# A change to a kernel

A Trainium2 kernel in Tile for eight cores. Each change is traced through the code before it is run; then its result is given, and at the end why.

## The inputs

From the reference program:

~~~python
D_MODEL = 1024
BATCH = 1
SEQ = 1024
DEPTH = 1
HEAD_DIM = 64
N_HEADS_DIL = 8
N_HEADS_FOX = 8
D_DIL = N_HEADS_DIL * HEAD_DIM
D_FOX = N_HEADS_FOX * HEAD_DIM
D_MIX = D_DIL + D_FOX
D_IN = 3 * D_DIL + 3 * D_FOX + N_HEADS_FOX
DILATED_BRANCHES = ((128, 1), (512, 4), (2048, 16))
SEG = 128
BLOCK_Q = 128
N_BUCKETS = 32
MAX_DISTANCE = 2048
N_GROUPS = 4
EXPERTS_PER_GROUP = 8
N_EXPERTS = N_GROUPS * EXPERTS_PER_GROUP
TOP_K_IN_GROUP = 2
D_EXPERT = 256
EPS = 1e-6
SCALE = HEAD_DIM ** -0.5
NEG_INF = -1e30
kernel_name = "hymba_dilated_fox_hmoe_layer"
_drawn_inputs = setup_float32
def setup_float32(seed: int = 0) -> dict:
    key = jax.random.key(0)
    ks = jax.random.split(key, 20)
    f32 = jnp.float32
    nrm = lambda k, shape, s: jax.random.normal(k, shape, f32) * s
    return {
        "x": nrm(ks[0], (BATCH, SEQ, D_MODEL), 1.0),
        "w_in": nrm(ks[1], (DEPTH, D_MODEL, D_IN), D_MODEL ** -0.5),
        "b_forget": 2.0 + nrm(ks[2], (DEPTH, N_HEADS_FOX), 0.5),
        "attn_norm": 1.0 + nrm(ks[3], (DEPTH, D_MODEL), 0.02),
        "out_norm_dil": 1.0 + nrm(ks[4], (DEPTH, D_DIL), 0.02),
        "out_norm_fox": 1.0 + nrm(ks[5], (DEPTH, D_FOX), 0.02),
        "w_out": nrm(ks[6], (DEPTH, D_MIX, D_MODEL), D_MIX ** -0.5),
        "ffn_norm": 1.0 + nrm(ks[7], (DEPTH, D_MODEL), 0.02),
        "w_router_group": nrm(ks[8], (DEPTH, D_MODEL, N_GROUPS), D_MODEL ** -0.5),
        "b_router_group": nrm(ks[9], (DEPTH, N_GROUPS), 0.01),
        "w_router_expert": nrm(ks[10], (DEPTH, D_MODEL, N_EXPERTS), D_MODEL ** -0.5),
        "b_router_expert": nrm(ks[11], (DEPTH, N_EXPERTS), 0.01),
        "w_expert_gate": nrm(ks[12], (DEPTH, N_EXPERTS, D_MODEL, D_EXPERT), D_MODEL ** -0.5),
        "w_expert_up": nrm(ks[13], (DEPTH, N_EXPERTS, D_MODEL, D_EXPERT), D_MODEL ** -0.5),
        "w_expert_down": nrm(ks[14], (DEPTH, N_EXPERTS, D_EXPERT, D_MODEL), D_EXPERT ** -0.5),
        "rel_bias": nrm(ks[15], (N_BUCKETS, N_HEADS_DIL), 0.5),
        "final_norm": 1.0 + nrm(ks[16], (D_MODEL,), 0.02),
    }
def setup_float32(seed=0):
    import zlib
    import numpy as np
    out = dict(_drawn_inputs(seed))
    spreads = {}
    factors = {'out_norm_dil': 3.134,
     'out_norm_fox': 3.173,
     'ffn_norm': 2.757,
     'b_router_group': 6.914,
     'b_router_expert': 4.002,
     'final_norm': 2.867}
    for name, (base, spread) in spreads.items():
        noise = np.random.default_rng([zlib.crc32(name.encode()), seed]).standard_normal(out[name].shape)
        drawn = base * np.exp(spread * noise) if base else spread * noise
        out[name] = __import__('jax').numpy.asarray(drawn.astype(out[name].dtype))
    for name, factor in factors.items():
        out[name] = (out[name] * factor).astype(out[name].dtype)
    return out
def setup_inputs():
    return {k: jnp.asarray(v).astype(jnp.bfloat16) for k, v in setup_float32(0).items()}
~~~

## The kernel

This version passes the check below. Parts that the changes do not touch are left out, as marked.

~~~python
import math
import numpy as np
import ml_dtypes
import concourse.bass as bass
from concourse import mybir
dt = mybir.dt
ALU = mybir.AluOpType
ACT = mybir.ActivationFunctionType
AX = mybir.AxisListType
BF, F16, F32, U32 = dt.bfloat16, dt.float16, dt.float32, dt.uint32
ALL = ("core_a", "core_b", "hbm")
GROUPS = [list(range(8))]
DBG = None
def input_shard_spec():
    return {
        "w_expert_gate": (None, ALL, None, None),
        "w_expert_up": (None, ALL, None, None),
        "w_expert_down": (None, ALL, None, None),
    }
def _bucket_tables():
    d = np.arange(-127, 1025)
    dc = np.maximum(d, 1).astype(np.float32)
    large = 16 + (np.log(dc / np.float32(16)) / np.float32(math.log(2048 / 16)) * np.float32(16)).astype(np.int32)
    bucket = np.where(d < 16, np.maximum(d, 0), np.minimum(large, 31))
    onehot = np.zeros((32, 1152), np.float32)
    onehot[bucket, np.arange(1152)] = 1.0
    onehot[:, d < 0] = 0.0
    cnt = ((d <= 128).astype(int) + ((d % 4 == 0) & (d <= 512)) + (d % 16 == 0)).astype(np.float64)
    logc = np.where((d >= 0) & (cnt > 0), np.log(np.maximum(cnt, 1)), -1e30).astype(np.float32)
    return onehot, logc[None, :]
def kernel(tc, ins, outs):
    nc = tc.nc
    pid = nc.partition_id()
    V, A, G, PE, SP = nc.vector, nc.scalar, nc.gpsimd, nc.tensor, nc.sync
    bf = ml_dtypes.bfloat16
    def dbg(name, ap):
        if DBG is not None and name in DBG:
            SP.dma_start(out=DBG[name], in_=ap)
# ... lines 39 to 43 left out
    iota_np = np.tile(np.arange(128, dtype=np.float32)[None, :], (128, 1))
# ... lines 45 to 57 left out
    with (
        tc.sbuf_pool(name="per", bufs=1) as per,
        tc.tile_pool(name="dram", bufs=1, space=bass.MemoryType.DRAM) as dram,
    ):
        def P(shape, dtype, name, bufs=1):
            return per.tile(shape, dtype, name=name, tag=name, bufs=bufs)
# ... lines 64 to 67 left out
        def T(shape, dtype, name, bufs=1):
            return a.tile(shape, dtype, name=name, tag=name, bufs=bufs)
# ... lines 70 to 73 left out
        def load_w(eng, i, k0=0, k1=8):
            eng.dma_start(
                out=wraw[:, k0:k1, i * 64 : (i + 1) * 64],
                in_=w_in[0, k0 * 128 : k1 * 128, bass.ds(pid * 64 + offs[i], 64)].rearrange("(k p) c -> p k c", p=128),
            )
        def load_xT(hf, k0, nk):
            SP.dma_start_transpose(
                out=xT[:, k0 : k0 + nk, hf * 512 : (hf + 1) * 512],
                in_=x_in[0, hf * 512 : (hf + 1) * 512, k0 * 128 : (k0 + nk) * 128],
            )
# ... lines 84 to 99 left out
        SP.dma_start(out=cbf[:], in_=cbf_d[:, :])
        load_xT(0, 6, 2)
        SP.dma_start(out=xo[:], in_=x_in[0, bass.ds(pid * 128, 128), :])
# ... lines 103 to 105 left out
        SP.dma_start(out=oh[:], in_=oh_d[:, :])
        SP.dma_start(out=lc[:], in_=lc_d[:, :])
# ... lines 108 to 113 left out
        SP.dma_start(out=ch[:], in_=ch_d[:, :])
        ident, striu, onesb, mN = (cbf[:, i * 128 : (i + 1) * 128] for i in range(4))
        identf, ntriuf, nonesf = (P([128, 128], F32, n) for n in ("identf", "ntriuf", "nonesf"))
        padrow = P([128, 1], F32, "padrow")
        iota, valsc, identh = ch[:, 0:128], ch[:, 128:224], ch[:, 224:352]
        QH, QL, KH, KL = (P([128, 1024], BF, n) for n in ("QH", "QL", "KH", "KL"))
        VR, VL = P([128, 8, 128], F16, "VR"), P([128, 8, 128], F16, "VL")
        W = P([128, 1024], F32, "W")
        NB = P([128, 1024], F32, "NB")
# ... lines 123 to 126 left out
        nhalf = P([128, 8], F32, "nhalf")
        G.memset(nhalf[:], -0.5)
        bv = dram.tile([1, 1152], F32, name="bv", tag="bv")
        Y = [dram.tile([1152, 512], BF, name=f"Y{c}", tag=f"Y{c}") for c in range(2)]
        H2 = dram.tile([1024, 1024], BF, name="H2", tag="H2")
        whi = T([128, 8, 385], BF, "whi")
        wlo = T([128, 8, 385], BF, "wlo")
        an = T([128, 8], F32, "an")
        V.tensor_copy(an[:], anb[:])
        def wprep(c0, c1, eng):
            for k in range(8):
                A.activation(out=whi[:, k, c0:c1], in_=wraw[:, k, c0:c1], func=ACT.Copy, scale=an[:, k : k + 1])
                eng.scalar_tensor_tensor(out=wlo[:, k, c0:c1], in0=wraw[:, k, c0:c1], scalar=an[:, k : k + 1], in1=whi[:, k, c0:c1], op0=ALU.mult, op1=ALU.subtract)
        rown = T([128, 2], F32, "rown")
        rrow = T([128, 128], F32, "rrow")
# ... lines 142 to 156 left out
        def acc():
            return pss.tile([128, 512], F32, name="s", tag="s")
        def bank(pool, name):
            return pool.tile([128, 512], F32, name=name, tag=name)
        def token_rstd():
# ... lines 162 to 169 left out
            with tc.collective(replica_groups=GROUPS, shared_outs=[rbc[:], rstd[:]], sems=2) as cc:
                i0 = cc.remote_dma_broadcast_einops(rbc[:], rrow[:], remote_sem=cc.sems[0], repeat="R p c -> S p R c")
                i1 = cc.remote_dma_broadcast_einops(rstd[:], rown[:, 1:2], remote_sem=cc.sems[1], repeat="R p c -> S p R c")
                cc.wait_inc(cc.sems[0], i0, acquire=[rbc[:]])
                cc.wait_inc(cc.sems[1], i1, acquire=[rstd[:]])
            V.scalar_tensor_tensor(out=ntriuf[:], in0=striu, scalar=-1.0, in1=ident, op0=ALU.mult, op1=ALU.subtract)
            G.memset(nonesf[:], -1.0)
        def qkproj(hf):
            sl = slice(hf * 512, (hf + 1) * 512)
            pp = [acc(), acc()]
            for k in range(8):
                for c in range(2):
                    for j, w in enumerate([whi, wlo]):
                        PE.matmul(pp[c][:], w[:, k, c * 128 : (c + 1) * 128], xT[:, k, sl], start=(k == 0 and j == 0), stop=(k == 7 and j == 1))
            return pp
        def qkout(hf, pp):
            sl = slice(hf * 512, (hf + 1) * 512)
            rb_ = rbc[:, hf * 4 : hf * 4 + 4].rearrange("p r c -> p (r c)")
            t32 = [T([128, 512], F32, f"t32{c}") for c in range(2)]
            for c in range(2):
                V.scalar_tensor_tensor(out=t32[c][:], in0=pp[c][:], scalar=0.125 if c == 0 else 1.0, in1=rb_, op0=ALU.mult, op1=ALU.mult)
            for c, H in enumerate([QH, KH]):
                A.copy(H[:, sl], t32[c][:])
            for c, (H, L) in enumerate([(QH, QL), (KH, KL)]):
                (V if hf == 0 else G).tensor_tensor(out=L[:, sl], in0=t32[c][:], in1=H[:, sl], op=ALU.subtract)
        def vproj(tp):
            ps = pspt.tile([128, 2, 256], F32, name="pt", tag="pt")
            for u in range(2):
                t = tp * 2 + u
                for k in range(8):
                    for j, w in enumerate([whi, wlo]):
                        PE.matmul(ps[:, u, 0:129], xT[:, k, t * 128 : (t + 1) * 128], w[:, k, 256:385], start=(k == 0 and j == 0), stop=(k == 7 and j == 1))
            return ps
        def vout(tp, ps):
            for u in range(2):
                t = tp * 2 + u
                A.activation(out=VR[:, t, :], in_=ps[:, u, 0:128], func=ACT.Copy, scale=rstd[:, t, 0:1])
                V.scalar_tensor_tensor(out=VL[:, t, :], in0=ps[:, u, 0:128], scalar=rstd[:, t, 0:1], in1=VR[:, t, :], op0=ALU.mult, op1=ALU.subtract)
            V.tensor_tensor(out=zf[:, tp * 2 : tp * 2 + 2], in0=ps[:, :, 128], in1=rstd[:, tp * 2 : tp * 2 + 2, 0], op=ALU.mult)
        def fgate(hf):
            sl = slice(hf * 4, hf * 4 + 4)
            z = zf[:, sl]
            V.tensor_scalar(out=z, in0=z, scalar1=bfo[:, 0:1], scalar2=None, op0=ALU.add)
            za = T([128, 4], F32, "za", bufs=2)
            V.scalar_tensor_tensor(out=za[:], in0=z, scalar=-1.0, in1=z, op0=ALU.mult, op1=ALU.max)
            yield
            A.activation(out=za[:], in_=za[:], func=ACT.Exp, scale=-1.0)
            A.activation(out=za[:], in_=za[:], func=ACT.Ln, bias=1.0)
            yield
            V.scalar_tensor_tensor(out=lf[:, sl], in0=z, scalar=0.0, in1=za[:], op0=ALU.min, op1=ALU.subtract)
            yield
            pr = acc()
            ts_ = osum(1)[:, 7, 0:4]
            PE.matmul(ts_, nonesf[:], lf[:, sl], start=True, stop=True)
            for tt in range(4):
                PE.matmul(pr[:, tt * 128 : (tt + 1) * 128], lf[:, hf * 4 + tt : hf * 4 + tt + 1].broadcast_to([128, 128]), ntriuf[:], start=True, stop=True)
            yield
            V.tensor_tensor_scan(out=inc[:, sl], data0=one4[:], data1=ts_, initial=0.0 if hf == 0 else inc[:, 3:4], op0=ALU.mult, op1=ALU.add)
            V.tensor_tensor(out=exc[:, sl], in0=inc[:, sl], in1=ts_, op=ALU.subtract)
            yield
            for tt in range(4):
                t = hf * 4 + tt
                A.activation(out=NB[:, t * 128 : (t + 1) * 128], in_=pr[:, tt * 128 : (tt + 1) * 128], func=ACT.Identity, bias=exc[:, t : t + 1])
            yield
        def biasvec():
            bvs = T([1, 1152], F32, "bvs")
            for c0 in range(0, 1152, 384):
                pb = bank(pso, "o")
                PE.matmul(pb[0:1, 0:384], rb[:], oh[:, c0 : c0 + 384], start=True, stop=True)
                V.tensor_tensor(out=bvs[:, c0 : c0 + 384], in0=pb[0:1, 0:384], in1=lc[:, c0 : c0 + 384], op=ALU.add)
            SP.dma_start(out=bv[:, :], in_=bvs[:])
            SP.dma_start(out=W[:], in_=bass.AP(bv.tensor, bv.offset, [[1, 128], [1, 1024]]))
        STEPS = [
            [(0, 0)], [(0, 1)], [(0, 2), (1, 0)], [(0, 7), (1, 1)], [(0, 6), (1, 2)],
            [(0, 5), (1, 7)], [(0, 4), (1, 6)], [(0, 3), (1, 5)], [(1, 4)], [(1, 3)],
        ]
        def osum(h):
            if h not in opsum:
                opsum[h] = pso.tile([128, 8, 64], F32, name="o", tag="o")
            return opsum[h]
        bank_of, t_of, p_of, pt_of, ps_of, opsum = {}, {}, {}, {}, {}, {}
        def chunk(I, ci):
            n = (I + 1) * 128
            return (ci * 512, min(512, n - ci * 512)) if ci * 512 < n else None
        def s_mm(k, ci):
            work = [(h, I, chunk(I, ci)) for h, I in STEPS[k] if chunk(I, ci)]
            for h, I, _ in work:
                bank_of[h, I, ci] = acc()
            for j, (q_, k_) in enumerate([(QH, KH), (QL, KH), (QH, KL)]):
                for h, I, (c0, w) in work:
                    r = slice(h * 64, h * 64 + 64)
                    last = h == 1 and c0 + w == (I + 1) * 128
                    PE.matmul(bank_of[h, I, ci][:, 0:w], q_[r, I * 128 : (I + 1) * 128], k_[r, c0 : c0 + w], start=(j == 0), stop=(j == 2 and not last))
            for h, I, (c0, w) in work:
                if h == 1 and c0 + w == (I + 1) * 128:
                    PE.matmul(bank_of[h, I, ci][:, w - 128 : w], ident, mN, start=False, stop=True)
        def s_max(k, ci):
            for h, I in STEPS[k]:
                if not chunk(I, ci):
                    continue
                c0, w = chunk(I, ci)
                if ci == 0:
                    t_of[h, I] = at.tile([128, 1024], F32, name=f"t{h}", tag=f"t{h}", bufs=2)
                xlo = I * 128 + 127 - (c0 + w - 1)
                b_ = W[:, xlo : xlo + w][:, ::-1] if h == 0 else NB[:, c0 : c0 + w]
                V.tensor_tensor_reduce(
                    out=t_of[h, I][:, c0 : c0 + w], in0=bank_of[h, I, ci][:, 0:w], in1=b_, scale=-1.0,
                    scalar=3e38 if ci == 0 else md[:, h, I, 0:1], op0=ALU.add, op1=ALU.min,
                    accum_out=md[:, h, I, ci : ci + 1],
                )
        def s_exp(k):
            for h, I in STEPS[k]:
                n, ci = (I + 1) * 128, 1 if I >= 4 else 0
                p = p_of[h, I] = at.tile([128, 1024], F16, name=f"p{h}", tag=f"p{h}", bufs=3)
                A.activation(out=p[:, 0:n], in_=t_of[h, I][:, 0:n], func=ACT.Exp, scale=-1.0, bias=md[:, h, I, ci : ci + 1], accum_out=den[:, h, I : I + 1])
        def p_tr(h, I):
            pt = pt_of[h, I] = pspt.tile([128, 8, 128], F16, name="pt", tag="pt")
            for J in range(I + 1):
                PE.transpose(pt[:, J, :], p_of[h, I][:, J * 128 : (J + 1) * 128], identh)
        def p_ev(h, I):
            ps = ps_of[h, I] = at.tile([128, 8, 128], F16, name="pts", tag="pts", bufs=3)
            (A.copy if h == 1 and I >= 5 else V.tensor_copy)(ps[:, 0 : I + 1], pt_of[h, I][:, 0 : I + 1])
        def p_pv(h, I):
            o = osum(h)
            for J in range(I + 1):
                for v_ in (VR, VL):
                    PE.matmul(o[:, I, :], ps_of[h, I][:, J, :], v_[:, J, h * 64 : (h + 1) * 64], start=(J == 0 and v_ is VR), stop=(J == I and v_ is VL))
        def p_norm(h, I):
            for sl in {2: [slice(0, 3)], 5: [slice(5, 8)], 3: [slice(3, 5)]}.get(I, []):
                V.reciprocal(out=rden[:, h, sl], in_=den[:, h, sl])
                V.tensor_tensor(out=osend[h][:, sl], in0=opsum[h][:, sl], in1=rden[:, h, sl].unsqueeze(2).broadcast_to([128, sl.stop - sl.start, 64]), op=ALU.mult)
        def step(k, between=lambda i: None):
            u = STEPS[k]
            nx = k + 2 if k + 2 < len(STEPS) else None
            p_tr(*u[0])
            if nx:
                s_mm(nx, 0)
            p_ev(*u[0])
            between(0)
            if len(u) > 1:
                p_tr(*u[1])
            if nx:
                s_max(nx, 0)
            p_pv(*u[0])
            if nx:
                s_mm(nx, 1)
            if len(u) > 1:
                p_ev(*u[1])
            p_norm(*u[0])
            between(1)
            if nx:
                s_max(nx, 1)
                s_exp(nx)
            if len(u) > 1:
                p_pv(*u[1])
                p_norm(*u[1])
            between(2)
        fz = T([128, 512], BF, "fz")
        V.memset(fz[:], 0.0)
        for _ in range(14):
            fl = acc()
            PE.matmul(fl[:], fz[:, 0:128], fz[:], start=True, stop=True)
        wprep(0, 256, V)
        pp0 = qkproj(0)
# ... lines 334 to 336 left out
        g2 = P([128, 2, 4], F32, "g2")
# ... lines 338 to 341 left out
        fgb = P([128, 1024], BF, "fgb")
        SP.dma_start(out=fgb[:], in_=ins["ffn_norm"][0:1, :].partition_broadcast(128))
        ngb = P([128, 1024], BF, "ngb")
        SP.dma_start(out=ngb[:], in_=ins["final_norm"][:].unsqueeze(0).partition_broadcast(128))
        brt = P([128, 36], BF, "brt")
        SP.dma_start(out=brt[:, 0:4], in_=ins["b_router_group"][0:1, :].partition_broadcast(128))
        SP.dma_start(out=brt[:, 4:36], in_=ins["b_router_expert"][0:1, :].partition_broadcast(128))
# ... lines 349 to 355 left out
        G.tensor_tensor(out=wrf[:], in0=wr[:], in1=fgc[:].unsqueeze(2).broadcast_to([128, 8, 36]), op=ALU.mult)
        zt = P([128, 1024], BF, "zt")
# ... lines 358 to 367 left out
        wo = at.tile([128, 8, 1024], BF, name="wo", tag="wo")
        G.tensor_copy(wo[0:1, 0, 0:1], KH[0:1, 0:1])
        SP.dma_start(out=wo[:], in_=ins["w_out"][0].rearrange("(k p) c -> p k c", p=128))
# ... lines 371 to 381 left out
        vout(1, v1)
        fg0, fg1 = fgate(0), None
        next(fg0)
        next(fg0)
        s_max(1, 0)
        s_exp(1)
        v2 = vproj(2)
        next(fg0)
        next(fg0)
        vout(2, v2)
        next(fg0)
        next(fg0)
        step(0)
        v3 = vproj(3)
        fg1 = fgate(1)
        step(1, lambda i: (vout(3, v3), next(fg1), next(fg1)) if i == 1 else None)
        next(fg1)
        step(2, lambda i: next(fg1) if i < 2 else next(fg1))
        pa.__exit__(None, None, None)
        pb_ = tc.sbuf_pool(name="pb", bufs=1, reuse_waits="tile")
        b = pb_.__enter__()
        def B(shape, dtype, name, bufs=1):
            return b.tile(shape, dtype, name=name, tag=name, bufs=bufs)
        coll = tc.collective(replica_groups=GROUPS, shared_outs=[orecv[0][:], orecv[1][:]], sems=2)
        cc = coll.__enter__()
        V.tensor_scalar(out=padrow[:], in0=valsc[:, 0:1], scalar1=1024.0, scalar2=None, op0=ALU.add)
        def send_o(h):
            inc_ = cc.remote_dma_broadcast_einops(orecv[h][:], osend[h][:], remote_sem=cc.sems[h], rearrange="R p S c -> S p R c")
            cc.wait_inc(cc.sems[h], inc_, acquire=[orecv[h][:]])
        for k in range(3, 10):
            step(k, lambda i: send_o(0) if i == 1 and k == 7 else send_o(1) if i == 2 and k == 9 else None)
        coll.__exit__(None, None, None)
        x1 = B([128, 1024], F32, "x1")
        x1a = B([128, 1024], F32, "x1a")
        ssq3 = B([128, 6], F32, "ssq3")
        rst3 = B([128, 4], F32, "rst3")
        OH = [B([128, 2, 4, 128], BF, f"OH{h}") for h in range(2)]
        pos = B([128, 32], F32, "pos")
        pos2 = B([128, 32, 2], F16, "pos2")
        vals = B([128, 8, 4, 3], F16, "vals")
        x1T = B([128, 8, 128], F32, "x1T")
        def m3():
            return bank(pso, "o")
        def tp3():
            return pspt.tile([128, 4, 128], F32, name="pt", tag="pt")
        if True:
            def osplit(h):
                tp = tp3()
                of_ = orecv[h][:].rearrange("p r c -> p (r c)")
                for k in range(4):
                    PE.transpose(tp[:, k, :], of_[:, k * 128 : (k + 1) * 128], identf[:])
                for k in range(4):
                    A.activation(out=OH[h][:, 0, k, :], in_=tp[:, k, :], func=ACT.Copy, scale=g2[:, h, k : k + 1])
                    V.scalar_tensor_tensor(out=OH[h][:, 1, k, :], in0=tp[:, k, :], scalar=g2[:, h, k : k + 1], in1=OH[h][:, 0, k, :], op0=ALU.mult, op1=ALU.subtract)
            def onorm(h):
                junk3 = B([128, 8, 64], BF, "junk3", bufs=2)
                A.activation(out=junk3[:], in_=orecv[h][:], func=ACT.Square, accum_out=ssq3[:, h : h + 1])
                G.tensor_scalar(out=ssq3[:, h : h + 1], in0=ssq3[:, h : h + 1], scalar1=1.0 / 512, scalar2=eps_c, op0=ALU.mult, op1=ALU.add)
                G.tensor_tensor(out=rst3[:, h : h + 1], in0=ssq3[:, h : h + 1], in1=nhalf[:, 0:1], op=ALU.pow)
            def oproj(h, c, j):
                for k in range(4):
                    PE.matmul(yps[h][c][:], OH[h][:, j, k, :], wo[:, h * 4 + k, c * 512 : (c + 1) * 512], start=(j == 0 and k == 0), stop=(j == 1 and k == 3))
            def resid(c):
                cs = slice(c * 512, (c + 1) * 512)
                V.scalar_tensor_tensor(out=x1a[:, cs], in0=yps[0][c][:], scalar=rst3[:, 0:1], in1=xo[:, cs], op0=ALU.mult, op1=ALU.add)
            for c in range(2):
                SP.dma_start(out=Y[c][:, :].rearrange("(b p) c -> p b c", p=128), in_=zt[:, 0:512].unsqueeze(1).broadcast_to([128, 9, 512]))
            yps = [[acc(), acc()], [acc(), acc()]]
            osplit(0)
            onorm(0)
# ... lines 452 to 462 left out
            for c in range(2):
                cs = slice(c * 512, (c + 1) * 512)
                V.scalar_tensor_tensor(out=x1[:, cs], in0=yps[1][c][:], scalar=rst3[:, 1:2], in1=x1a[:, cs], op0=ALU.mult, op1=ALU.add)
                junk4 = B([128, 512], BF, "junk4", bufs=2)
                tp = tp3()
                for k in range(4):
                    PE.transpose(tp[:, k, :], x1[:, (c * 4 + k) * 128 : (c * 4 + k + 1) * 128], identf[:])
                if c == 0:
                    oproj(1, 1, 1)
                A.activation(out=junk4[:], in_=x1[:, cs], func=ACT.Square, accum_out=ssq3[:, 2 + c : 3 + c])
                A.copy(x1T[:, c * 4 : c * 4 + 4], tp[:])
                if c == 0:
                    G.tensor_scalar(out=ssq3[:, 4:5], in0=ssq3[:, 2:3], scalar1=1.0 / 1024, scalar2=eps_c, op0=ALU.mult, op1=ALU.add)
            manual.__exit__(None, None, None)
            dbg("x1", x1[:])
            V.scalar_tensor_tensor(out=ssq3[:, 5:6], in0=ssq3[:, 3:4], scalar=1.0 / 1024, in1=ssq3[:, 4:5], op0=ALU.mult, op1=ALU.add)
            G.tensor_tensor(out=rst3[:, 2:3], in0=ssq3[:, 5:6], in1=nhalf[:, 0:1], op=ALU.pow)
            u1 = B([128, 512], F32, "u1")
            V.tensor_tensor(out=u1[:], in0=x1[:, 512:1024], in1=fgb[:, 512:1024], op=ALU.mult)
            h2 = [B([128, 512], BF, f"h2{c}") for c in range(2)]
            msk = B([128, 8, 4], BF, "msk")
            cwl = B([128, 8, 4], F32, "cwl")
            coll = tc.collective(replica_groups=GROUPS, shared_outs=[H2[:, :], msk[:], cwl[:]], sems=4)
            cc = coll.__enter__()
            pl = m3()
            for k in range(8):
                PE.matmul(pl[:, 0:36], x1T[:, k, :], wrf[:, k, :], start=(k == 0), stop=(k == 7))
            lg = B([128, 36], F32, "lg")
            V.scalar_tensor_tensor(out=lg[:], in0=pl[:, 0:36], scalar=rst3[:, 2:3], in1=brt[:], op0=ALU.mult, op1=ALU.add)
            V.scalar_tensor_tensor(out=h2[0][:], in0=x1[:, 0:512], scalar=rst3[:, 2:3], in1=fgb[:, 0:512], op0=ALU.mult, op1=ALU.mult)
            A.activation(out=h2[1][:], in_=u1[:], func=ACT.Copy, scale=rst3[:, 2:3])
            inca = cc.remote_dma_broadcast_einops(H2[:, 0:512], h2[0][:], remote_sem=cc.sems[0], repeat="R p c -> S (R p) c")
            dbg("lg", lg[:])
            sc = B([128, 16], F32, "sc")
            V.reduce_max(out=sc[:, 0:1], in_=lg[:, 0:4], axis=AX.X)
            V.tensor_scalar(out=sc[:, 1:2], in0=sc[:, 0:1], scalar1=-1.0, scalar2=None, op0=ALU.mult)
            ge = B([128, 4], F32, "ge")
            A.activation(out=ge[:], in_=lg[:, 0:4], func=ACT.Exp, bias=sc[:, 1:2], accum_out=sc[:, 2:3])
            pen = B([128, 4], F32, "pen")
            V.tensor_scalar(out=pen[:], in0=lg[:, 0:4], scalar1=sc[:, 0:1], scalar2=-1e30, op0=ALU.is_lt, op1=ALU.mult)
            sel = B([128, 4, 8], F32, "sel")
            V.tensor_tensor(out=sel[:], in0=lg[:, 4:36].rearrange("p (g e) -> p g e", g=4), in1=pen[:].unsqueeze(2).broadcast_to([128, 4, 8]), op=ALU.add)
            selv = sel[:].rearrange("p g e -> p (g e)")
            top = B([128, 8], F32, "top")
            V.max(out=top[:], in_=selv)
            smask = B([128, 32], BF, "smask")
            V.tensor_scalar(out=smask[:], in0=selv, scalar1=top[:, 1:2], scalar2=None, op0=ALU.is_ge)
            incm = cc.remote_dma_broadcast_einops(msk[:], smask[:], remote_sem=cc.sems[3], rearrange="R t (S e) -> S t R e")
            cc.wait_inc(cc.sems[3], incm, acquire=[msk[:]])
            V.tensor_scalar(out=sc[:, 3:4], in0=top[:, 0:1], scalar1=-1.0, scalar2=None, op0=ALU.mult)
            ee = B([128, 32], F32, "ee")
            A.activation(out=ee[:], in_=selv, func=ACT.Exp, bias=sc[:, 3:4])
            warm = B([128, 1], F32, "warm")
            A.activation(out=warm[:], in_=ee[:, 0:1], func=ACT.Silu)
            cw = B([128, 32], F32, "cw")
            V.scalar_tensor_tensor(out=cw[:], in0=selv, scalar=top[:, 1:2], in1=ee[:], op0=ALU.is_ge, op1=ALU.mult, accum_out=sc[:, 4:5])
            V.tensor_tensor(out=sc[:, 5:6], in0=sc[:, 4:5], in1=sc[:, 2:3], op=ALU.mult)
            V.reciprocal(out=sc[:, 6:7], in_=sc[:, 5:6])
            V.tensor_scalar(out=cw[:], in0=cw[:], scalar1=sc[:, 6:7], scalar2=None, op0=ALU.mult)
            dbg("cw", cw[:])
            incc = cc.remote_dma_broadcast_einops(cwl[:], cw[:], remote_sem=cc.sems[2], rearrange="R t (S e) -> S t R e")
            incb = cc.remote_dma_broadcast_einops(H2[:, 512:1024], h2[1][:], remote_sem=cc.sems[1], repeat="R p c -> S (R p) c")
            cc.wait_inc(cc.sems[2], incc, acquire=[cwl[:]])
            cc.wait_inc(cc.sems[0], inca, acquire=[H2[:, 0:512]])
            cc.wait_inc(cc.sems[1], incb, acquire=[H2[:, 512:1024]])
            coll.__exit__(None, None, None)
            G.tensor_copy(vals[:].rearrange("p t e v -> p (t e v)"), valsc)
            pp = m3()
            mflat = msk[:].rearrange("p t e -> p (t e)")
            PE.matmul(pp[:, 0:32], striu, mflat, start=True, stop=False)
            for t in range(7):
                PE.matmul(
                    pp[:, 4 * (t + 1) : 32].rearrange("p (t e) -> p t e", e=4), onesb,
                    msk[:, t, :].unsqueeze(1).broadcast_to([128, 7 - t, 4]), start=False, stop=(t == 6),
                )
            V.scalar_tensor_tensor(out=pos[:], in0=mflat, scalar=-2048.0, in1=pp[:, 0:32], op0=ALU.mult, op1=ALU.add)
            V.tensor_scalar(
                out=pos2[:].rearrange("p (e t) b -> p t e b", e=4), in0=pos[:].rearrange("p (t e) -> p t e", e=4).unsqueeze(3).broadcast_to([128, 8, 4, 2]),
# ... lines 541 to 545 left out
        patt.__exit__(None, None, None)
        pc_ = tc.sbuf_pool(name="pc", bufs=1, reuse_waits="tile")
        b = pc_.__enter__()
        with (
            tc.psum_pool(name="pid", bufs=1) as pidp,
            tc.psum_pool(name="ptx", bufs=2) as ptx,
            tc.psum_pool(name="pgu", bufs=2) as pgu,
            tc.psum_pool(name="pyd", bufs=3) as pyd,
        ):
            idv = B([128, 4, 3], F32, "idv")
            ib = B([128, 4], F32, "ib")
            gi = [B([128, 1], U32, f"gi{e}") for e in range(4)]
            si = [B([128, 1], U32, f"si{e}") for e in range(4)]
            xg = [None] * 4
            for e in range(4):
                oneh = B([128, 8, 128], F16, "oneh", bufs=2)
                V.tensor_tensor(
                    out=oneh[:].rearrange("p t (a b) -> p t a b", b=2),
                    in0=iota.rearrange("p (a b) -> p a b", b=2).unsqueeze(1).broadcast_to([128, 8, 64, 2]),
                    in1=pos2[:, e * 8 : e * 8 + 8].unsqueeze(2).broadcast_to([128, 8, 64, 2]), op=ALU.is_equal,
                )
                pi = pidp.tile([128, 512], F32, name="pi", tag="pi")
                for t in range(8):
                    PE.matmul(pi[:, 0:3], oneh[:, t, :], vals[:, t, e, :], start=(t == 0), stop=(t == 7))
                V.tensor_copy(gi[e][:], pi[:, 0:1])
                V.tensor_copy(idv[:, e, :], pi[:, 0:3])
                xg[e] = B([128, 1024], BF, f"xg{e}")
                G.indirect_dma_start(out=xg[e][:], out_offset=None, in_=H2[:, :], in_offset=bass.IndirectOffsetOnAxis(ap=gi[e][:, 0:1], axis=0))
            for _ in range(7):
                fl = pyd.tile([128, 512], F32, name="yp", tag="yp")
                PE.matmul(fl[:], oneh[:, 0, :], oneh[:, 0:4, :], start=True, stop=True)
            V.tensor_scalar(out=ib[:], in0=idv[:, :, 1], scalar1=-1.0, scalar2=1.0, op0=ALU.mult, op1=ALU.add)
            V.scalar_tensor_tensor(out=ib[:], in0=ib[:], scalar=padrow[:, 0:1], in1=idv[:, :, 0], op0=ALU.mult, op1=ALU.add)
            for e in range(4):
                V.tensor_copy(si[e][:], ib[:, e : e + 1])
            def xpose(e):
                tp = ptx.tile([128, 8, 128], BF, name="tpx", tag="tpx")
                for k in range(8):
                    PE.transpose(tp[:, k, :], xg[e][:, k * 128 : (k + 1) * 128], ident)
                xgT = B([128, 8, 128], BF, "xgT", bufs=2)
                V.tensor_copy(xgT[:, 0:5], tp[:, 0:5])
                A.copy(xgT[:, 5:8], tp[:, 5:8])
                return xgT
            def gateup(e, xgT):
                pg = pgu.tile([128, 4, 128], F32, name="pg", tag="pg")
                sg = B([128, 2, 128], F32, "sg", bufs=2)
                he = B([128, 2, 128], BF, "he", bufs=2)
                for c in range(2):
                    for q, wt in ((0, wg), (1, wu)):
                        for k in range(8):
                            PE.matmul(pg[:, q * 2 + c, :], wt[:, e, k, c * 128 : (c + 1) * 128], xgT[:, k, :], start=(k == 0), stop=(k == 7))
                    A.activation(out=sg[:, c], in_=pg[:, c, :], func=ACT.Silu)
                    V.tensor_tensor(out=he[:, c], in0=sg[:, c], in1=pg[:, 2 + c, :], op=ALU.mult)
                return he
            def down(e, he):
                for c in range(2):
                    yp = pyd.tile([128, 512], F32, name="yp", tag="yp")
                    for k in range(2):
                        PE.matmul(yp[:], he[:, k, :], wd[:, e, k, c * 512 : (c + 1) * 512], start=(k == 0), stop=(k == 1))
                    ys = B([128, 512], BF, f"ys{c}", bufs=2)
                    if c == 0:
                        A.activation(out=ys[:], in_=yp[:], func=ACT.Copy, scale=idv[:, e, 2:3])
                    else:
                        V.tensor_scalar(out=ys[:], in0=yp[:], scalar1=idv[:, e, 2:3], scalar2=None, op0=ALU.mult)
                    G.indirect_dma_start(
                        out=Y[c][:, :], out_offset=bass.IndirectOffsetOnAxis(ap=si[e][:, 0:1], axis=0), in_=ys[:], in_offset=None,
                        compute_op=ALU.add, oob_is_err=True,
                    )
                return ys
            hprev = None
            for e in range(4):
# ... lines 617 to 620 left out
                hprev = he
            lasty = down(3, hprev)
            for _ in range(18):
                fl = pyd.tile([128, 512], F32, name="yp", tag="yp")
                PE.matmul(fl[:], lasty[:, 0:128], lasty[:], start=True, stop=True)
        NQ, QW = 4, 256
        yr = [B([128, 8, QW], BF, f"yr{c}") for c in range(NQ)]
        every = [B([128, 8, QW], BF, f"every{c}") for c in range(NQ)]
        rall = B([128, 8, 1], F32, "rall")
        x2 = B([128, 1024], F32, "x2")
        ssq5 = B([128, 8], F32, "ssq5")
        r5 = B([128, 1], F32, "r5")
        with (
            tc.collective(replica_groups=GROUPS, shared_outs=[t_[:] for t_ in yr + every] + [rall[:]], sems=2 * NQ + 1) as cc,
            tc.psum_pool(name="pz", bufs=1) as pz,
        ):
            for c in range(NQ):
                y0 = (c % 2) * QW
                i_ = cc.remote_dma_broadcast_einops(yr[c][:], Y[c // 2][0:1024, y0 : y0 + QW], remote_sem=cc.sems[c], rearrange="R (S p) c -> S p R c")
                cc.wait_inc(cc.sems[c], i_, acquire=[yr[c][:]])
            def ag(c):
                i_ = cc.remote_dma_broadcast_einops(every[c][:], of[c][:], remote_sem=cc.sems[NQ + c], repeat="R p c -> S p R c")
                cc.wait_inc(cc.sems[NQ + c], i_, acquire=[every[c][:]])
            of = [B([128, QW], BF, f"of{c}") for c in range(NQ)]
            for c in range(NQ):
                cs = slice(c * QW, (c + 1) * QW)
                zp = pz.tile([128, 512], F32, name=f"zp{c}", tag=f"zp{c}")
                for R in range(8):
                    PE.matmul(zp[:, 0:QW], ident, yr[c][:, R, :], start=(R == 0), stop=(R == 7))
                V.tensor_tensor(out=x2[:, cs], in0=zp[:, 0:QW], in1=x1[:, cs], op=ALU.add)
                V.tensor_tensor(out=of[c][:], in0=x2[:, cs], in1=ngb[:, cs], op=ALU.mult)
# ... lines 652 to 660 left out
            ir = cc.remote_dma_broadcast_einops(rall[:], r5[:], remote_sem=cc.sems[2 * NQ], repeat="R p f -> S p R f")
            cc.wait_inc(cc.sems[2 * NQ], ir, acquire=[rall[:]])
            ag(NQ - 1)
            ov = outs[0][0].rearrange("(r p) c -> p r c", p=128)
# ... lines 665 to 674 left out
~~~

## The check

Each version is built for the chip and then run in the instruction-level simulator with its race detector on. The run must end, and the outputs must be finite and agree with the reference within bounds. A version can fail by a data race, a semaphore race, a deadlock, NaN or inf, wrong values, a read of memory that it has not written, or a refusal by the build. The simulator fills memory that was never written with NaN and refuses most reads of bytes that still belong to an earlier tile. Tile gives a tile its slot at its first write; tiles of one tag take their slots in the order in which the code first writes them, while other ready work may be reordered; a deadlock over slots is found when the kernel is built.

## Change 1, to the kernel above

~~~diff
--- before.py
+++ after.py
@@ -127,8 +127,8 @@
         nhalf = P([128, 8], F32, "nhalf")
         G.memset(nhalf[:], -0.5)
         bv = dram.tile([1, 1152], F32, name="bv", tag="bv")
-        Y = [dram.tile([1152, 512], BF, name=f"Y{c}", tag=f"Y{c}") for c in range(2)]
-        H2 = dram.tile([1024, 1024], BF, name="H2", tag="H2")
+        Y = dram.tile([1152, 1024], BF, name="Y", tag="Y")
+        H2 = dram.tile([1024, 1026], BF, name="H2", tag="H2")
         whi = T([128, 8, 385], BF, "whi")
         wlo = T([128, 8, 385], BF, "wlo")
         an = T([128, 8], F32, "an")
@@ -204,6 +204,8 @@
             for u in range(2):
                 t = tp * 2 + u
                 A.activation(out=VR[:, t, :], in_=ps[:, u, 0:128], func=ACT.Copy, scale=rstd[:, t, 0:1])
+            for u in range(2):
+                t = tp * 2 + u
                 V.scalar_tensor_tensor(out=VL[:, t, :], in0=ps[:, u, 0:128], scalar=rstd[:, t, 0:1], in1=VR[:, t, :], op0=ALU.mult, op1=ALU.subtract)
             V.tensor_tensor(out=zf[:, tp * 2 : tp * 2 + 2], in0=ps[:, :, 128], in1=rstd[:, tp * 2 : tp * 2 + 2, 0], op=ALU.mult)
         def fgate(hf):
@@ -240,8 +242,8 @@
             SP.dma_start(out=bv[:, :], in_=bvs[:])
             SP.dma_start(out=W[:], in_=bass.AP(bv.tensor, bv.offset, [[1, 128], [1, 1024]]))
         STEPS = [
-            [(0, 0)], [(0, 1)], [(0, 2), (1, 0)], [(0, 7), (1, 1)], [(0, 6), (1, 2)],
-            [(0, 5), (1, 7)], [(0, 4), (1, 6)], [(0, 3), (1, 5)], [(1, 4)], [(1, 3)],
+            [(0, 0)], [(0, 1)], [(0, 2), (1, 0)], [(0, 7), (1, 1), (1, 2)],
+            [(0, 6), (1, 7)], [(0, 5), (1, 6)], [(0, 4), (1, 5)], [(0, 3), (1, 4)], [(1, 3)],
         ]
         def osum(h):
             if h not in opsum:
@@ -306,23 +308,25 @@
                 s_mm(nx, 0)
             p_ev(*u[0])
             between(0)
+            if nx:
+                s_max(nx, 0)
             if len(u) > 1:
                 p_tr(*u[1])
-            if nx:
-                s_max(nx, 0)
-            p_pv(*u[0])
+                p_ev(*u[1])
             if nx:
                 s_mm(nx, 1)
-            if len(u) > 1:
-                p_ev(*u[1])
+            p_pv(*u[0])
             p_norm(*u[0])
             between(1)
             if nx:
                 s_max(nx, 1)
                 s_exp(nx)
-            if len(u) > 1:
-                p_pv(*u[1])
-                p_norm(*u[1])
+            for w in u[2:]:
+                p_tr(*w)
+                p_ev(*w)
+            for w in u[1:]:
+                p_pv(*w)
+                p_norm(*w)
             between(2)
         fz = T([128, 512], BF, "fz")
         V.memset(fz[:], 0.0)
@@ -391,12 +395,16 @@
         vout(2, v2)
         next(fg0)
         next(fg0)
-        step(0)
         v3 = vproj(3)
         fg1 = fgate(1)
-        step(1, lambda i: (vout(3, v3), next(fg1), next(fg1)) if i == 1 else None)
+        step(0)
+        vout(3, v3)
         next(fg1)
-        step(2, lambda i: next(fg1) if i < 2 else next(fg1))
+        next(fg1)
+        step(1, lambda i: next(fg1) if i == 0 else next(fg1) if i == 1 else None)
+        next(fg1)
+        next(fg1)
+        step(2)
         pa.__exit__(None, None, None)
         pb_ = tc.sbuf_pool(name="pb", bufs=1, reuse_waits="tile")
         b = pb_.__enter__()
@@ -408,14 +416,14 @@
         def send_o(h):
             inc_ = cc.remote_dma_broadcast_einops(orecv[h][:], osend[h][:], remote_sem=cc.sems[h], rearrange="R p S c -> S p R c")
             cc.wait_inc(cc.sems[h], inc_, acquire=[orecv[h][:]])
-        for k in range(3, 10):
-            step(k, lambda i: send_o(0) if i == 1 and k == 7 else send_o(1) if i == 2 and k == 9 else None)
+        for k in range(3, 9):
+            step(k, lambda i: send_o(0) if i == 1 and k == 7 else send_o(1) if i == 2 and k == 8 else None)
         coll.__exit__(None, None, None)
         x1 = B([128, 1024], F32, "x1")
         x1a = B([128, 1024], F32, "x1a")
         ssq3 = B([128, 6], F32, "ssq3")
         rst3 = B([128, 4], F32, "rst3")
-        OH = [B([128, 2, 4, 128], BF, f"OH{h}") for h in range(2)]
+        OH = [[B([128, 4, 128], BF, f"OH{h}{j}") for j in range(2)] for h in range(2)]
         pos = B([128, 32], F32, "pos")
         pos2 = B([128, 32, 2], F16, "pos2")
         vals = B([128, 8, 4, 3], F16, "vals")
@@ -426,13 +434,15 @@
             return pspt.tile([128, 4, 128], F32, name="pt", tag="pt")
         if True:
             def osplit(h):
-                tp = tp3()
                 of_ = orecv[h][:].rearrange("p r c -> p (r c)")
-                for k in range(4):
-                    PE.transpose(tp[:, k, :], of_[:, k * 128 : (k + 1) * 128], identf[:])
-                for k in range(4):
-                    A.activation(out=OH[h][:, 0, k, :], in_=tp[:, k, :], func=ACT.Copy, scale=g2[:, h, k : k + 1])
-                    V.scalar_tensor_tensor(out=OH[h][:, 1, k, :], in0=tp[:, k, :], scalar=g2[:, h, k : k + 1], in1=OH[h][:, 0, k, :], op0=ALU.mult, op1=ALU.subtract)
+                for kk in range(0, 4, 2):
+                    tp = tp3()
+                    for k in range(kk, kk + 2):
+                        PE.transpose(tp[:, k, :], of_[:, k * 128 : (k + 1) * 128], identf[:])
+                    for k in range(kk, kk + 2):
+                        A.activation(out=OH[h][0][:, k, :], in_=tp[:, k, :], func=ACT.Copy, scale=g2[:, h, k : k + 1])
+                    for k in range(kk, kk + 2):
+                        V.scalar_tensor_tensor(out=OH[h][1][:, k, :], in0=tp[:, k, :], scalar=g2[:, h, k : k + 1], in1=OH[h][0][:, k, :], op0=ALU.mult, op1=ALU.subtract)
             def onorm(h):
                 junk3 = B([128, 8, 64], BF, "junk3", bufs=2)
                 A.activation(out=junk3[:], in_=orecv[h][:], func=ACT.Square, accum_out=ssq3[:, h : h + 1])
@@ -440,12 +450,17 @@
                 G.tensor_tensor(out=rst3[:, h : h + 1], in0=ssq3[:, h : h + 1], in1=nhalf[:, 0:1], op=ALU.pow)
             def oproj(h, c, j):
                 for k in range(4):
-                    PE.matmul(yps[h][c][:], OH[h][:, j, k, :], wo[:, h * 4 + k, c * 512 : (c + 1) * 512], start=(j == 0 and k == 0), stop=(j == 1 and k == 3))
+                    PE.matmul(yps[h][c][:], OH[h][j][:, k, :], wo[:, h * 4 + k, c * 512 : (c + 1) * 512], start=(j == 0 and k == 0), stop=(j == 1 and k == 3))
             def resid(c):
                 cs = slice(c * 512, (c + 1) * 512)
                 V.scalar_tensor_tensor(out=x1a[:, cs], in0=yps[0][c][:], scalar=rst3[:, 0:1], in1=xo[:, cs], op0=ALU.mult, op1=ALU.add)
-            for c in range(2):
-                SP.dma_start(out=Y[c][:, :].rearrange("(b p) c -> p b c", p=128), in_=zt[:, 0:512].unsqueeze(1).broadcast_to([128, 9, 512]))
+            SP.dma_start(out=Y[:, :].rearrange("(b p) c -> p b c", p=128), in_=zt[:].unsqueeze(1).broadcast_to([128, 9, 1024]))
+            h2 = [B([128, 512], BF, f"h2{c}") for c in range(2)]
+            msk = B([128, 8, 4], BF, "msk")
+            cwl = B([128, 8, 4], F32, "cwl")
+            coll = tc.collective(replica_groups=GROUPS, shared_outs=[H2[:, :], msk[:], cwl[:]], sems=5)
+            cc = coll.__enter__()
+            inch = []
             yps = [[acc(), acc()], [acc(), acc()]]
             osplit(0)
             onorm(0)
@@ -463,6 +478,8 @@
             for c in range(2):
                 cs = slice(c * 512, (c + 1) * 512)
                 V.scalar_tensor_tensor(out=x1[:, cs], in0=yps[1][c][:], scalar=rst3[:, 1:2], in1=x1a[:, cs], op0=ALU.mult, op1=ALU.add)
+                V.tensor_tensor(out=h2[c][:], in0=x1[:, cs], in1=fgb[:, cs], op=ALU.mult)
+                inch.append(cc.remote_dma_broadcast_einops(H2[:, cs], h2[c][:], remote_sem=cc.sems[c], repeat="R p c -> S (R p) c"))
                 junk4 = B([128, 512], BF, "junk4", bufs=2)
                 tp = tp3()
                 for k in range(4):
@@ -477,21 +494,12 @@
             dbg("x1", x1[:])
             V.scalar_tensor_tensor(out=ssq3[:, 5:6], in0=ssq3[:, 3:4], scalar=1.0 / 1024, in1=ssq3[:, 4:5], op0=ALU.mult, op1=ALU.add)
             G.tensor_tensor(out=rst3[:, 2:3], in0=ssq3[:, 5:6], in1=nhalf[:, 0:1], op=ALU.pow)
-            u1 = B([128, 512], F32, "u1")
-            V.tensor_tensor(out=u1[:], in0=x1[:, 512:1024], in1=fgb[:, 512:1024], op=ALU.mult)
-            h2 = [B([128, 512], BF, f"h2{c}") for c in range(2)]
-            msk = B([128, 8, 4], BF, "msk")
-            cwl = B([128, 8, 4], F32, "cwl")
-            coll = tc.collective(replica_groups=GROUPS, shared_outs=[H2[:, :], msk[:], cwl[:]], sems=4)
-            cc = coll.__enter__()
+            incr = cc.remote_dma_broadcast_einops(H2[:, 1024:1026], rst3[:, 2:3].bitcast(BF), remote_sem=cc.sems[4], repeat="R p c -> S (R p) c")
             pl = m3()
             for k in range(8):
                 PE.matmul(pl[:, 0:36], x1T[:, k, :], wrf[:, k, :], start=(k == 0), stop=(k == 7))
             lg = B([128, 36], F32, "lg")
             V.scalar_tensor_tensor(out=lg[:], in0=pl[:, 0:36], scalar=rst3[:, 2:3], in1=brt[:], op0=ALU.mult, op1=ALU.add)
-            V.scalar_tensor_tensor(out=h2[0][:], in0=x1[:, 0:512], scalar=rst3[:, 2:3], in1=fgb[:, 0:512], op0=ALU.mult, op1=ALU.mult)
-            A.activation(out=h2[1][:], in_=u1[:], func=ACT.Copy, scale=rst3[:, 2:3])
-            inca = cc.remote_dma_broadcast_einops(H2[:, 0:512], h2[0][:], remote_sem=cc.sems[0], repeat="R p c -> S (R p) c")
             dbg("lg", lg[:])
             sc = B([128, 16], F32, "sc")
             V.reduce_max(out=sc[:, 0:1], in_=lg[:, 0:4], axis=AX.X)
@@ -508,7 +516,6 @@
             smask = B([128, 32], BF, "smask")
             V.tensor_scalar(out=smask[:], in0=selv, scalar1=top[:, 1:2], scalar2=None, op0=ALU.is_ge)
             incm = cc.remote_dma_broadcast_einops(msk[:], smask[:], remote_sem=cc.sems[3], rearrange="R t (S e) -> S t R e")
-            cc.wait_inc(cc.sems[3], incm, acquire=[msk[:]])
             V.tensor_scalar(out=sc[:, 3:4], in0=top[:, 0:1], scalar1=-1.0, scalar2=None, op0=ALU.mult)
             ee = B([128, 32], F32, "ee")
             A.activation(out=ee[:], in_=selv, func=ACT.Exp, bias=sc[:, 3:4])
@@ -521,10 +528,11 @@
             V.tensor_scalar(out=cw[:], in0=cw[:], scalar1=sc[:, 6:7], scalar2=None, op0=ALU.mult)
             dbg("cw", cw[:])
             incc = cc.remote_dma_broadcast_einops(cwl[:], cw[:], remote_sem=cc.sems[2], rearrange="R t (S e) -> S t R e")
-            incb = cc.remote_dma_broadcast_einops(H2[:, 512:1024], h2[1][:], remote_sem=cc.sems[1], repeat="R p c -> S (R p) c")
+            cc.wait_inc(cc.sems[0], inch[0], acquire=[H2[:, 0:512]])
+            cc.wait_inc(cc.sems[1], inch[1], acquire=[H2[:, 512:1024]])
+            cc.wait_inc(cc.sems[4], incr, acquire=[H2[:, 1024:1026]])
+            cc.wait_inc(cc.sems[3], incm, acquire=[msk[:]])
             cc.wait_inc(cc.sems[2], incc, acquire=[cwl[:]])
-            cc.wait_inc(cc.sems[0], inca, acquire=[H2[:, 0:512]])
-            cc.wait_inc(cc.sems[1], incb, acquire=[H2[:, 512:1024]])
             coll.__exit__(None, None, None)
             G.tensor_copy(vals[:].rearrange("p t e v -> p (t e v)"), valsc)
             pp = m3()
@@ -556,9 +564,9 @@
             ib = B([128, 4], F32, "ib")
             gi = [B([128, 1], U32, f"gi{e}") for e in range(4)]
             si = [B([128, 1], U32, f"si{e}") for e in range(4)]
-            xg = [None] * 4
+            xg, ohs = [None] * 4, [None] * 4
             for e in range(4):
-                oneh = B([128, 8, 128], F16, "oneh", bufs=2)
+                oneh = ohs[e] = B([128, 8, 128], F16, f"oneh{e}")
                 V.tensor_tensor(
                     out=oneh[:].rearrange("p t (a b) -> p t a b", b=2),
                     in0=iota.rearrange("p (a b) -> p a b", b=2).unsqueeze(1).broadcast_to([128, 8, 64, 2]),
@@ -566,11 +574,15 @@
                 )
                 pi = pidp.tile([128, 512], F32, name="pi", tag="pi")
                 for t in range(8):
-                    PE.matmul(pi[:, 0:3], oneh[:, t, :], vals[:, t, e, :], start=(t == 0), stop=(t == 7))
+                    PE.matmul(pi[:, 0:1], oneh[:, t, :], valsc.rearrange("p (t e v) -> p t e v", t=8, e=4)[:, t, e, 0:1], start=(t == 0), stop=(t == 7))
                 V.tensor_copy(gi[e][:], pi[:, 0:1])
-                V.tensor_copy(idv[:, e, :], pi[:, 0:3])
-                xg[e] = B([128, 1024], BF, f"xg{e}")
+                xg[e] = B([128, 1026], BF, f"xg{e}")
                 G.indirect_dma_start(out=xg[e][:], out_offset=None, in_=H2[:, :], in_offset=bass.IndirectOffsetOnAxis(ap=gi[e][:, 0:1], axis=0))
+            pi = pidp.tile([128, 512], F32, name="pi", tag="pi")
+            for e in range(4):
+                for t in range(8):
+                    PE.matmul(pi[:, e * 3 : e * 3 + 3], ohs[e][:, t, :], vals[:, t, e, :], start=(t == 0), stop=(t == 7))
+            V.tensor_copy(idv[:].rearrange("p e v -> p (e v)"), pi[:, 0:12])
             for _ in range(7):
                 fl = pyd.tile([128, 512], F32, name="yp", tag="yp")
                 PE.matmul(fl[:], oneh[:, 0, :], oneh[:, 0:4, :], start=True, stop=True)
@@ -579,6 +591,7 @@
             for e in range(4):
                 V.tensor_copy(si[e][:], ib[:, e : e + 1])
             def xpose(e):
+                V.tensor_scalar(out=xg[e][:, 0:1024], in0=xg[e][:, 0:1024], scalar1=xg[e][:, 1024:1026].bitcast(F32), scalar2=None, op0=ALU.mult)
                 tp = ptx.tile([128, 8, 128], BF, name="tpx", tag="tpx")
                 for k in range(8):
                     PE.transpose(tp[:, k, :], xg[e][:, k * 128 : (k + 1) * 128], ident)
@@ -598,19 +611,19 @@
                     V.tensor_tensor(out=he[:, c], in0=sg[:, c], in1=pg[:, 2 + c, :], op=ALU.mult)
                 return he
             def down(e, he):
+                ys = B([128, 1024], BF, "ys", bufs=2)
                 for c in range(2):
                     yp = pyd.tile([128, 512], F32, name="yp", tag="yp")
                     for k in range(2):
                         PE.matmul(yp[:], he[:, k, :], wd[:, e, k, c * 512 : (c + 1) * 512], start=(k == 0), stop=(k == 1))
-                    ys = B([128, 512], BF, f"ys{c}", bufs=2)
                     if c == 0:
-                        A.activation(out=ys[:], in_=yp[:], func=ACT.Copy, scale=idv[:, e, 2:3])
+                        A.activation(out=ys[:, 0:512], in_=yp[:], func=ACT.Copy, scale=idv[:, e, 2:3])
                     else:
-                        V.tensor_scalar(out=ys[:], in0=yp[:], scalar1=idv[:, e, 2:3], scalar2=None, op0=ALU.mult)
-                    G.indirect_dma_start(
-                        out=Y[c][:, :], out_offset=bass.IndirectOffsetOnAxis(ap=si[e][:, 0:1], axis=0), in_=ys[:], in_offset=None,
-                        compute_op=ALU.add, oob_is_err=True,
-                    )
+                        V.tensor_scalar(out=ys[:, 512:1024], in0=yp[:], scalar1=idv[:, e, 2:3], scalar2=None, op0=ALU.mult)
+                G.indirect_dma_start(
+                    out=Y[:, :], out_offset=bass.IndirectOffsetOnAxis(ap=si[e][:, 0:1], axis=0), in_=ys[:], in_offset=None,
+                    compute_op=ALU.add, oob_is_err=True,
+                )
                 return ys
             hprev = None
             for e in range(4):
@@ -622,7 +635,7 @@
             lasty = down(3, hprev)
             for _ in range(18):
                 fl = pyd.tile([128, 512], F32, name="yp", tag="yp")
-                PE.matmul(fl[:], lasty[:, 0:128], lasty[:], start=True, stop=True)
+                PE.matmul(fl[:], lasty[:, 0:128], lasty[:, 0:512], start=True, stop=True)
         NQ, QW = 4, 256
         yr = [B([128, 8, QW], BF, f"yr{c}") for c in range(NQ)]
         every = [B([128, 8, QW], BF, f"every{c}") for c in range(NQ)]
@@ -635,8 +648,8 @@
             tc.psum_pool(name="pz", bufs=1) as pz,
         ):
             for c in range(NQ):
-                y0 = (c % 2) * QW
-                i_ = cc.remote_dma_broadcast_einops(yr[c][:], Y[c // 2][0:1024, y0 : y0 + QW], remote_sem=cc.sems[c], rearrange="R (S p) c -> S p R c")
+                y0 = c * QW
+                i_ = cc.remote_dma_broadcast_einops(yr[c][:], Y[0:1024, y0 : y0 + QW], remote_sem=cc.sems[c], rearrange="R (S p) c -> S p R c")
                 cc.wait_inc(cc.sems[c], i_, acquire=[yr[c][:]])
             def ag(c):
                 i_ = cc.remote_dma_broadcast_einops(every[c][:], of[c][:], remote_sem=cc.sems[NQ + c], repeat="R p c -> S p R c")
~~~

### Trace

1. Hunks in order.
- `Y` becomes one DRAM tile [1152,1024]; `H2` widens to [1024,1026].
- `vout` splits its loop into two ACT copies, then two DVE ops.
- `STEPS` goes from ten entries to nine; entry 3 has three units.
- `step` moves `p_ev`, `s_max` and `p_pv`, and loops over `u[1:]` and `u[2:]`.
- The `fgate(1)` calls and `vproj(3)`/`vout(3)` move around `step(0)` to `step(2)`; the later loop ends at 8 and `send_o(1)` is at k == 8.
- `OH` becomes four tiles; `osplit` takes two `pt` tiles per head.
- Y zeroing is one DMA from all of `zt`.
- The `H2` collective opens earlier, with sems 0 to 4. `h2` is sent unnormalised; `rst3[:, 2:3]` travels as two bf16 columns; the waits move to the end.
- One-hots get four tags; `gi` comes from `valsc`; `idv` from one late `pi`; `xpose` multiplies by the gathered rstd; `ys` is one [128,1024] tile with one scatter.

2. `vout`. ACT and VectorE read one PSUM bank. `VL` of u=0 needs `VR[:, t]`, now written one ACT instruction earlier in program order. The dependence is tracked and same-bank pairs are serialised, so only timing changes.

3. Does the new `STEPS` cover every unit once? Head 0: 0,1,2,7,6,5,4,3. Head 1: 0 (step 2), 1 and 2 (step 3), 7,6,5,4 (steps 4 to 7), 3 (step 8). That is sixteen units. `p_norm` fires at I=2 for 0:3, at I=5 for 5:8 and at I=3 for 3:5; with order 0,1,2,7,6,5,4,3 each range is finished when it fires. At k=7 `p_norm(0,3)` precedes `between(1)`, so `send_o(0)` has all of `osend[0]`. At k=8 `p_norm(1,3)` precedes `between(2)`.

4. Do slots run short at the three-unit step? Step 1 runs `s_mm(3,0)`, which takes three `s` banks. `yps` names four `s` tiles in the passing code, so at least four banks likely exist. `s_max(3,0)` then releases them on VectorE. `s_mm(3,1)` takes one bank for (0,7), and `pr` in `fgate` one more: five first writes, three already released by instructions written earlier. `t1` has two slots: (1,0) was consumed by `s_exp(2)` in step 0, so (1,1) and (1,2) fit. `p1` has three: (1,0),(1,1),(1,2). The fourth, (1,7), is written at the end of step 2, after `p_tr(1,0)` in that step. In step 3 `pts` has three slots for three units, and `p_pv(0,7)` frees one first. The cycle question closes on these orders.

5. `vproj(3)` now holds a `pt` slot through `step(0)`. Step 0 has one unit, `p_tr(0,0)`, released by its `p_ev`. `osplit`, `tp3` and attention share tag `pt`; its `bufs` lies in left-out lines. The old `step` wrote `p_tr(*u[1])` after `p_ev(*u[0])`, so no line forces two. With one slot, `v3` would be held until `vout(3, v3)`, written after `p_tr(0,0)`: a cycle. The banks used are four for `s`, at least two for `o` (both `osum` tiles are live together), leaving two for `pt` if the eight are all used. The passing code also held `v2` across only `fgate` work, which settles nothing; a small doubt remains.

6. Is `NB` complete in time? `fgate` has six segments. After step 0: segments 1 and 2; step 1: 3 and 4; afterwards 5 and 6. Columns 512:1024 are first read by `s_max(4,1)` for (1,7), in step 2, so they are written earlier. `zf[:, 4:8]` is written by `vout(2)` and `vout(3)` before segment 1. `ts_` sits in `osum(1)[:, 7, 0:4]`; `p_pv(1,0)` comes in step 2, after segment 5 reads it. Its `start=True` clears bits in that bank, not data (the Trainium skill, PSUM page), and no head-1 group is open then.

7. `osplit`. Each `tp` has only two of four columns written, and only those two are read. `oproj` uses `OH[h][j][:, k, :]`, matching the new shape [128,4,128]; all k are written by kk=0 and kk=2. Lines 452 to 462 are left out.

8. Y. `zt` is [128,1024], but the old line read only columns 0:512. Its fill is in left-out lines 358 to 367, so this cannot be settled. Source rows: 9 blocks × 128 = 1152. Scatters write 1024 columns, and pad slots go to 1024+p, inside 1152. The exchange reads `y0 = c * QW`: 0,256,512,768, covering every column.

9. Collective. Sems: 0 and 1 for `h2`, 2 `cw`, 3 mask, 4 rstd; each has one send and one wait. The gather reads H2 columns 0:1026, and the three acquires cover 0:512, 512:1024 and 1024:1026. `mflat` and `cwl` are read after their acquires too. The collective opens before `manual.__exit__` and closes after it; the object behind `manual` is in unseen lines.

10. Rstd transport. `rst3[:, 2:3].bitcast(BF)` is 4 bytes, two bf16. `xg[:, 1024:1026]` starts at byte 2048, a multiple of 4, so the fp32 view is aligned. VectorE takes a [P,1] pointer scalar at its own dtype (the Trainium skill, VectorE page). The in-place write covers 0:1024 and leaves the scalar alone. Can the halves look like NaN? The low 16 bits of an fp32, seen as bf16, have an all-ones exponent in about one of 256 patterns: roughly four of 1024 tokens. A plain copy keeps the bits, and only the fp32 view is used in arithmetic. Whether a check inspects copied bf16 values is not shown; that is the main residue.

11. Values. Old H2 held `x1*rstd*g`; now bf16(`x1*g`) is multiplied by rstd and rounded again. That adds one bf16 rounding. The router still uses the fp32 `x1T`, so selection does not move.

12. Dispatch. `valsc` viewed as t,e,v gives the token id in column 0, as `vals` was copied from it. Empty slots give 0, a valid row. The final `pi` has four sequential groups in columns 0:3, 3:6, 6:9 and 9:12; each start clears bits after the previous group completed, and its data stays. `ohs[e]` persists under separate tags, so no slot is reused early. The one-hots grow by about 4 KiB; the total cannot be formed. The filler's `lasty[:, 0:512]` is written by ACT.

13. Weighing: no certain fault appears. The riskiest new access is the gather of the bit-cast rstd, closed by `cc.wait_inc(cc.sems[4], incr, acquire=[H2[:, 1024:1026]])`. Behind it rank a finiteness check on those bits, then the unseen `zt` fill and `pt` count. The forecast is a pass.

Verdict before the run: it passes the check (chance of passing: 66 in 100).

### Result

The version produced NaN or inf.

~~~text
concourse.bass_interp.WorkerFailure: Worker process crashed during simulation: 3 (exit code 1), 6 (exit code 1)
Worker 3 raised bass_rust.NonfiniteError: rst3_1067 has 1 nan elements, 0.390625%
(The other workers' errors are in this exception's `raised`, and on stderr.)
~~~

## Trying a fix

Step 10's residue is the fault: `rst3_1067` was read as [128,2] bf16, 256 elements, and 1/256 is the printed 0.390625%. Worker 6's error is not printed. The bf16 gather of `H2` reads the same bits, so the columns must hold finite values: high part and remainder, summed after the gather.

~~~diff
--- before.py
+++ after.py
@@ -495,5 +495,8 @@
             V.scalar_tensor_tensor(out=ssq3[:, 5:6], in0=ssq3[:, 3:4], scalar=1.0 / 1024, in1=ssq3[:, 4:5], op0=ALU.mult, op1=ALU.add)
             G.tensor_tensor(out=rst3[:, 2:3], in0=ssq3[:, 5:6], in1=nhalf[:, 0:1], op=ALU.pow)
-            incr = cc.remote_dma_broadcast_einops(H2[:, 1024:1026], rst3[:, 2:3].bitcast(BF), remote_sem=cc.sems[4], repeat="R p c -> S (R p) c")
+            rsb = B([128, 2], BF, "rsb")
+            V.tensor_copy(rsb[:, 0:1], rst3[:, 2:3])
+            V.tensor_tensor(out=rsb[:, 1:2], in0=rst3[:, 2:3], in1=rsb[:, 0:1], op=ALU.subtract)
+            incr = cc.remote_dma_broadcast_einops(H2[:, 1024:1026], rsb[:], remote_sem=cc.sems[4], repeat="R p c -> S (R p) c")
             pl = m3()
             for k in range(8):
@@ -592,5 +595,7 @@
                 V.tensor_copy(si[e][:], ib[:, e : e + 1])
             def xpose(e):
-                V.tensor_scalar(out=xg[e][:, 0:1024], in0=xg[e][:, 0:1024], scalar1=xg[e][:, 1024:1026].bitcast(F32), scalar2=None, op0=ALU.mult)
+                rg = B([128, 1], F32, "rg", bufs=2)
+                V.tensor_tensor(out=rg[:], in0=xg[e][:, 1024:1025], in1=xg[e][:, 1025:1026], op=ALU.add)
+                V.tensor_scalar(out=xg[e][:, 0:1024], in0=xg[e][:, 0:1024], scalar1=rg[:, 0:1], scalar2=None, op0=ALU.mult)
                 tp = ptx.tile([128, 8, 128], BF, name="tpx", tag="tpx")
                 for k in range(8):
~~~

Both bf16 columns now hold finite numbers, so neither the send nor the gather can meet a NaN pattern. Their fp32 sum keeps about sixteen significant bits of the rstd, far finer than the bf16 rounding of `h2`. The new tiles take well under 1 KiB per partition. The build had already accepted the slots. What stays open is what the crash hid: the unseen fill of `zt`, the accuracy bounds, and the later exchange. Chance of passing: 84 in 100.

The patched version passed the check.

The run confirms that the stop is gone; the patched version was not run on a chip. The patch cures the fault that the check reports: `rsb` carries finite values instead of raw halves, and no order is added. It mends nothing that a chip would have computed wrongly, since there the raw halves would only be copied and then viewed as fp32 again. It gives up the bit-exact rstd and adds three small VectorE instructions' worth of code, the one in `xpose` executed per expert. Carrying the bits end to end in a 4-byte type is another place to mend, untried. Neither hunk was tested alone.

## Why change 1 failed

The deciding rule, read off the message, is that a NaN that a copying send reads from an intermediate tile stops the run "during simulation", though it is only copied, and that the dtype of the view through which it is read decides what counts as one. The check's text lists "NaN or inf" as a failure but does not say where it looks. Before the change `H2` held only true bf16 values, and each core applied its own rstd in fp32 before the send, so no raw fp32 half was ever read as bf16.

On a chip only the checker objects: send and gather are bf16 to bf16 without a cast, the Trainium skill's DMA page makes a plain copy the default operation, and `bitcast(F32)` restores the original bits before any arithmetic (not run).

The trace in hindsight. Step 10 reached the place and went wrong in weighing it. It counted "roughly four of 1024 tokens" with an all-ones exponent, then left "Whether a check inspects copied bf16 values is not shown", and step 13 ranked it behind the gather and forecast a pass. The check's list of failures names "NaN or inf" apart from its demand on the outputs, and does not limit it to them. With `.bitcast(BF)` as the view through which the send reads its source, its own count made a NaN-looking element very likely somewhere in eight cores.

Step 5's "no line forces two" is false by its own reading of the written order. The earlier code wrote `v3 = vproj(3)` and released it in `vout(3, v3)` at `i == 1` of `step(1, ...)`, after `p_tr(0, 1)` had taken a `pt` slot. The passing code thus already held `v3` across the first write of another `pt` tile, the pattern that step 5 suspected, and it was built; so the suspected cycle closes. The `zt` doubt of step 8 is settled by the run: the patched version keeps the wider read of `zt` and passes.

To carry over. When a change moves fp32 bits through a buffer or send that is read as bf16, count how often the low half has an all-ones exponent: this simulator reports such a half as NaN even when it is only copied. With all mantissa bits zero the half is an inf, which the check also lists as a failure; no run here shows one being copied.
